# A change to a kernel

A Trainium2 kernel in raw Bass. Each change is traced through the code before it is run; then its result is given, and at the end why.

## The inputs

From the reference program:

~~~python
D_MODEL = 1024
BATCH = 1
SEQ = 1024
DEPTH = 1
D_MIX = D_MODEL
D_SGU = D_MIX // 2
SGU_GROUPS = 4
SGU_GROUP_DIM = D_SGU // SGU_GROUPS
CHUNK = 128
N_HEADS = 8
HEAD_DIM = (D_MIX - D_SGU) // N_HEADS
N_KV_HEADS = 2
GQA_GROUP = N_HEADS // N_KV_HEADS
ROT_DIM = HEAD_DIM // 4
ROPE_THETA = 500000.0
IDX_HEADS = 8
IDX_DIM = 64
TOPK_MAX = 256
Q_BLOCK = 128
D_FF = 4 * D_MODEL
EPS = 1e-6
COL_SIZES = (D_SGU, D_SGU,
             N_HEADS * HEAD_DIM,
             N_KV_HEADS * HEAD_DIM,
             N_KV_HEADS * HEAD_DIM,
             IDX_HEADS * IDX_DIM,
             IDX_DIM,
             IDX_HEADS)
D_IN = sum(COL_SIZES)
_first_inputs = first_inputs
_narrow_inputs = first_inputs
RWKV_WIDTH = D_MODEL // 2
RWKV_HEAD = 64
RWKV_HEADS = RWKV_WIDTH // RWKV_HEAD
DECAY_LORA = 64
AAA_LORA = 64
GATE_LORA = 128
LNX_EPS = 64e-5
DECAY_SCALE = math.exp(-0.5)
SSM_WIDTH = D_MODEL // 2
SSM_GROUP = 16
SSM_GROUPS = SSM_WIDTH // SSM_GROUP
SSM_STATE = 64
def setup_inputs(seed=0):
    out = dict(first_inputs(seed))
    for name, value in second_inputs(seed + 1).items():
        if name != "x":
            out[name + "_2"] = value
    return out
def setup_inputs(seed=0):
    import zlib
    import numpy as np
    out = dict(_drawn_inputs(seed))
    spreads = {}
    factors = {}
    for name, (base, spread) in spreads.items():
        noise = np.random.default_rng([zlib.crc32(name.encode()), seed]).standard_normal(out[name].shape)
        drawn = base * np.exp(spread * noise) if base else spread * noise
        out[name] = __import__('jax').numpy.asarray(drawn.astype(out[name].dtype))
    for name, factor in factors.items():
        out[name] = (out[name] * factor).astype(out[name].dtype)
    return out
~~~

## The kernel

This version passes the check below. Parts that the changes do not touch are left out, as marked.

~~~python
from contextlib import ExitStack, nullcontext
import numpy as np
import concourse.bass as bass
from concourse import mybir
P = 128
S = 1024
D = 1024
HALF = 512
KT = D // P
NT = S // P
D_SGU = 512
HEADS = 8
# ... lines 13 to 15 left out
FT = D_FF // P
# ... lines 17 to 19 left out
SHIFT_TILES = 14
# ... lines 21 to 61 left out
        self.sem = nc.alloc_semaphore(name) if ctx is None else ctx.enter_context(nc.semaphore(name))
        self.n = 0
    def at(self, count):
        return self.n + count
class Share:
    def __init__(self, of, base, every=1):
        self.sem, self.of, self.base, self.every = of.sem, of, base, every
    def at(self, count):
        return self.of.n + self.base + self.every * count
class Core:
# ... lines 72 to 75 left out
        self.psum = ctx.enter_context(nc.psum_tensor("psum", [P, 8, HALF], F32))
# ... lines 77 to 79 left out
        self.mod = self.sbuf(ctx, "mod", [P, 48])
# ... lines 81 to 89 left out
        self.acc_free = self.flag("acc_free")
# ... lines 91 to 125 left out
    def stay_busy(self, pe, bank, times):
        for _ in range(times):
            pe.matmul(self.psum[:, bank, 0:P], self.const("ident"), self.const("ident"), start=True, stop=True)
# ... lines 129 to 133 left out
        at = COL_AT[name][0] + t
        return self.cols[:, at:at + n]
    def const(self, name):
        at, n = CONST_AT[name]
        return self.consts[:, at:at + n]
class Chain:
    def __init__(self, eng, of):
        self.eng, self.of, self.n = eng, of, of.n
    def step(self, ins):
        ins.then_inc(self.of.sem, 1)
        self.n += 1
        return self.n
    def wait(self, n=None):
        self.eng.wait_ge(self.of.sem, self.n if n is None else n)
# ... lines 148 to 151 left out
    sem, value = chain
# ... lines 153 to 169 left out
def rms_norm(nc, K, ctx, src, tiles, out, gain, bias=None, add=None, size=None, eps="eps",
             side=None, store=None):
    size = size or tiles * P
    with ExitStack() as ctx:
        sq = K.sbuf(ctx, "squares", [P, 2, S])
        odd = K.sbuf(ctx, "odd_squares", [P, S])
        root = K.sbuf(ctx, "root", [P, S])
# ... lines 177 to 277 left out
def opening(nc, K, x, of, cos, sin, room, w_val):
    LATER = 2 * KT
    FIRST_BY_PE, ALTERNATE = KT + 1, 3
    psum = K.psum
    with ExitStack() as ctx:
# ... lines 283 to 286 left out
        root, angle, turns, second = (room[:, n, :] for n in (4, 5, 6, 7))
# ... lines 288 to 297 left out
        _, after = K.turn_of_ring()
        by_pe = [s for s in range(FIRST_BY_PE, LATER) if (s - FIRST_BY_PE) % 2 == 0 or s > FIRST_BY_PE + 2 * (ALTERNATE - 1)]
        by_dve = [s for s in range(LATER) if s not in by_pe]
        at = {}
# ... lines 302 to 308 left out
        with nc.Block(no_gpsimd_drain=True) as block:
# ... lines 310 to 368 left out
            def _(dve):
                c = Chain(dve, K.dve_done)
                def add_slab(i):
# ... lines 372 to 377 left out
                    else:
                        dve.wait_ge(slab_added.sem, i)
                        ins = dve.scalar_tensor_tensor(out=to, in0=w, scalar=silu_c[:, k:k + 1], in1=to,
# ... lines 381 to 421 left out
                    act.wait_ge(K.dve_done.sem, at["mod"])
# ... lines 423 to 473 left out
def rotate_and_score(nc, K, x, parts, rot, cos, sin, packed, partner, score, val, w_idx, w_val, bits):
# ... lines 475 to 477 left out
    psum = K.psum
    used0, loaded0 = K.slab_used.n + RING, [f.n for f in K.slab_loaded]
    ahead, after = K.turn_of_ring()
# ... lines 481 to 485 left out
    with ExitStack() as ctx:
# ... lines 487 to 502 left out
        def wait_used(eng, t):
            eng.wait_ge(K.slab_used.sem, used0 + t + 1)
# ... lines 505 to 514 left out
        with nc.Block(no_gpsimd_drain=True) as block:
# ... lines 516 to 656 left out
            def _(dve):
# ... lines 658 to 677 left out
                def add_mod(q):
# ... lines 679 to 689 left out
                    else:
                        dve.wait_ge(mod_added.sem, mod_added.n + q)
                        ins = dve.scalar_tensor_tensor(out=to, in0=slab, scalar=weight, in1=to, op0=ALU.mult,
                                                       op1=ALU.add)
                    ins.then_inc(mod_added.sem, 1)
                def add_head(i):
# ... lines 696 to 703 left out
                    else:
                        dve.wait_ge(score_added, i)
                        ins = dve.scalar_tensor_tensor(out=to, in0=relu(i), scalar=w, in1=to, op0=ALU.mult, op1=ALU.add)
# ... lines 707 to 742 left out
def select_and_gate(nc, K, parts, merged, score, bits, rot, found, cos, sin, packed):
    high, low = parts
    zu = merged[:, 0:4, :]
    TILES = len(SCORED)
# ... lines 747 to 752 left out
    ahead, after = K.turn_of_ring()
    assert ahead
    with ExitStack() as ctx:
# ... lines 756 to 765 left out
        count = K.sbuf(ctx, "count", [P, TILES])
# ... lines 767 to 769 left out
        step = ints("step_bits", [P, 31, TILES])
# ... lines 771 to 791 left out
        with nc.Block(no_gpsimd_drain=True) as block:
# ... lines 793 to 953 left out
            def _(pool):
# ... lines 955 to 988 left out
                def rotate_last(part):
                    rows, other = packed[turned_rows, :], partner[turned_rows, :]
                    if part == 0:
                        pool.wait_ge(rows_packed, 6 * 16 * len(LAST_ROTATED))
                        ins = pool.tensor_tensor(out=rows, in0=rows, in1=cos[turned_rows, :], op=ALU.mult)
                    elif part == 1:
                        ins = pool.tensor_tensor(out=other, in0=other, in1=sin[turned_rows, :], op=ALU.mult)
                    else:
                        pool.wait_ge(rotated, 2)
                        ins = pool.tensor_tensor(out=rows, in0=rows, in1=other, op=ALU.subtract)
# ... lines 999 to 1032 left out
            def _(dve):
# ... lines 1034 to 1075 left out
                def add_mod_bias():
# ... lines 1077 to 1081 left out
                    for first, gain in ((16, "g_post_mix"), (40, "g_post_ffn")):
                        ins = dve.tensor_tensor(out=K.mod[:, first:first + 8], in0=K.mod[:, first:first + 8],
# ... lines 1084 to 1108 left out
                for i in range(31):
# ... lines 1110 to 1116 left out
                    taken = c.step(dve.scalar_tensor_tensor(out=take[:, ours], in0=count[:, ours], scalar=TOPK - 0.5,
# ... lines 1118 to 1121 left out
                    added = add_bit(ours, bit, taken)
# ... lines 1123 to 1151 left out
def attend(nc, K, rot, val, never, found, out, gated):
# ... lines 1153 to 1165 left out
    def due(at, first, every):
        a, rest = divmod(at - first, every)
# ... lines 1168 to 1174 left out
        count, need = K.sbuf(ctx, "count", [P, 1]), K.sbuf(ctx, "ties_needed", [P, 1])
# ... lines 1176 to 1189 left out
        psum = K.psum
# ... lines 1191 to 1468 left out
def mix_and_ffn(nc, K, x_twin, room_twin, hid_twin, weights, x_from, w_up, w_down, gain, bias, first, x_dram, kept, out=None, shared_block=None):
    OUTS, MIX, PAIRS, STEPS = 4, 2 * KT, FT // 2, 56
    SLOTS, REC = 6, 7 * HALF
    x_kept, p1_kept_dram, hid_dram, s2_dram = kept
    ahead, after = K.turn_of_ring()
    assert ahead
    halves = (slice(0, HALF), slice(HALF, S))
    (x, x_operand), (room, room_operand), (hid_b, hid_operand) = x_twin, room_twin, hid_twin
    psum = K.psum
    ones = K.const("ones")
    used0, loaded0 = K.slab_used.n + RING, [f.n for f in K.slab_loaded]
    def plain(at):
        return at.bitcast(F32)
    def tiles(buf, i, n=1):
        return buf[:, i * HALF:(i + n) * HALF]
    if first:
        SQUARES = [("POOL", KT), ("DVE", KT), ("DVE", OUTS), ("DVE", OUTS), ("DVE", OUTS), ("POOL", KT), ("DVE", OUTS - 1),
                   ("PE", 1), ("PE", KT)]
        X2_0, X2_1, Y_0A, Y_1A, Y_1B, X3_1, Y_0E, Y_0L, X3_0 = range(9)
# ... lines 1488 to 1490 left out
    begin, takers, counts = [], [], {"PE": 0, "DVE": 0}
# ... lines 1492 to 1500 left out
    X3_0_SUMS = counts["PE"] - KT
# ... lines 1502 to 1514 left out
    w_landed, tiles_by, w_adds_by = [], [], []
# ... lines 1516 to 1519 left out
    made = [0]
    with ExitStack() as ctx:
# ... lines 1522 to 1525 left out
        pair_high, pair_low = pairs_operand[:, 0:KT * HALF], pairs_operand[:, KT * HALF:2 * KT * HALF]
        source = [(pair_high, pair_low), (late_operand[:, 0:KT * HALF], late_operand[:, KT * HALF:2 * KT * HALF])]
        flat_x, flat_r = (at[:].rearrange("p t s -> p (t s)") for at in (x, room))
        flat_x_operand, flat_r_operand = (at[:].rearrange("p t s -> p (t s)") for at in (x_operand, room_operand))
# ... lines 1530 to 1536 left out
        acc_down, tmp_down = flat_r[:, 6 * HALF:7 * HALF], flat_r[:, 7 * HALF:8 * HALF]
        root_o_down, root_x_down, acc_early = parts[:, 0:2 * HALF], parts[:, 2 * HALF:4 * HALF], parts[:, 4 * HALF:5 * HALF]
# ... lines 1539 to 1558 left out
        (w_rounded, w_split, pair_rounded, pair_split) = K.slab_high, K.slab_split, K.tile_high, K.tile_split
# ... lines 1560 to 1567 left out
        later_x_stored = K.shared_flag("ffn_later_x_stored")
# ... lines 1569 to 1572 left out
        SLABS, OPERANDS = MIX + PAIRS + 1, MIX + KT
# ... lines 1574 to 1579 left out
        tile_ended = Share(product, len(order))
# ... lines 1581 to 1590 left out
        added0 = added.n + (0 if first else MIX)
        def wait(eng, of, count):
            eng.wait_ge(of.sem, of.at(count))
# ... lines 1594 to 1606 left out
        def wait_used(eng, n):
            if n < MIX:
                eng.wait_ge(K.slab_used.sem, used0 + n + 1)
            elif n == MIX:
                wait_product(eng, "p1", 0)
            else:
                wait_product(eng, "p2", n - MIX - 1)
        def wait_taken(eng, j):
            who, count = takers[j]
            wait(eng, {"PE": sq_summed, "DVE": acc_added}[who], count)
        def sq_at(j):
            if first and j < begin[Y_0A]:
                return tiles(flat_r, 8 + j % 2)
            if first and begin[X3_1] <= j < begin[Y_0E]:
                return tiles(pairs, 8 + j - begin[X3_1])
            return sq_down[j % 4]
        def taken_first(j):
# ... lines 1624 to 1627 left out
            deep = 2 if first and j < begin[Y_0A] else 4
# ... lines 1629 to 1639 left out
        def residual(h, t):
            return x[:, t, halves[h]]
        NORMED, AHEAD = OPERANDS + 5 + STEPS, SLABS + 2 * PAIRS + STEPS
        def next_high(h, t):
            return x_operand[:, t, halves[h]]
        def next_low(h, t):
# ... lines 1646 to 1653 stand in the diff
                def load(n):
                    slot = n % RING
                    wait(sp, w_split, n - RING + 1)
# ... lines 1657 to 1664 left out
                def keep_x(h):
                    if first:
                        wait(sp, added, KT * (h + 1))
                    else:
                        wait(sp, added, KT * (h + 1))
                    sp.dma_start(x_kept[:, :, halves[h]], x[:, :, halves[h]]).then_inc(x_stored.sem, 16)
# ... lines 1671 to 1781 left out
                for n in range(STEPS):
                    if 4 <= n + 3 < STEPS:
                        load_w(n + 3)
                    if n + 4 < STEPS:
# ... lines 1786 to 1791 left out
                    if n == 54 and not first:
                        for t in range(OUTS):
# ... lines 1794 to 1806 stand in the diff
                        wait(sp, scaled, t + 1)
                        sp.dma_start(out[:, t, halves[1]], tiles(written[1], t)).then_inc(K.store_done.sem, 16)
                    for t in range(KT):
                        wait(sp, scaled, KT + t + 1)
                        sp.dma_start(out[:, t, halves[0]], tiles(written[0], t)).then_inc(K.store_done.sem, 16)
                    wait(sp, K.store_done, 32 * KT)
            @block.tensor
            def _(pe):
                def sum_of(bank, of, begins=True, ends=True):
                    return pe.matmul(psum[:, bank, :], ones, of, start=begins, stop=ends)
                def mix(half, t, inside=None):
                    i = half * KT + t
                    wait(pe, w_split, i + 1)
                    if i >= 3:
                        wait(pe, mix_squared if first else added, i - 2)
                    for k in range(KT):
                        if t == 0:
                            wait(pe, pair_split, half * KT + k + 1)
# ... lines 1825 to 1832 left out
                def mix_first_two():
# ... lines 1834 to 1836 left out
                    def terms_of_high(i, ks, w, opens=False):
                        for k in ks:
                            if i == 0 and opens:
                                wait(pe, pair_rounded, k + 1)
                            term(i, k, w, high, start=opens and k == 0)
                    def terms_of_low(i, ks):
                        for k in ks:
                            if i == 0:
                                wait(pe, pair_split, k + 1)
# ... lines 1846 to 1865 left out
                def sum_joined(bank, of, count):
                    wait(pe, squares_joined, count)
                    sum_of(bank, of).then_inc(sq_summed.sem, 1)
# ... lines 1869 to 1871 left out
                def sum_squares(bank, group, begins=True, idle=0):
                    many = SQUARES[group][1]
                    for i in range(many):
                        j = begin[group] + i
                        K.stay_busy(pe, 4, idle)
                        wait(pe, sq_made, j + 1)
                        sum_of(bank, sq_at(j), begins=begins and i == 0, ends=i == many - 1).then_inc(sq_summed.sem, 1)
# ... lines 1879 to 1884 left out
                def early(what, m):
                    w_at, k0, slab = (HALF, 0, m) if what == "p1" else (0, KT // 2, m + 1)
                    w = w_high(slab), w_low(slab)
                    for k in range(OUTS):
                        if what == "p1" and m == 0:
                            pe.wait_ge(pair_split.sem, split0 + k + 1)
                        if what == "p2" and m == 0:
                            pe.wait_ge(pair_split.sem, split0 + OUTS + k + 1)
# ... lines 1893 to 1903 left out
                def down(what, n, u):
                    whi, wlo, hhi, hlo = sets[n % 2]
                    last = steps[n + 1][0] != what if n + 1 < STEPS else True
                    if what == "p65":
                        for slot, base, opens in ((1, 0, False), (0, OUTS, u == 0)):
                            for t in range(OUTS):
                                if slot == 0 and u == 0:
                                    wait(pe, c_added, t + 1)
                                pass_over(psum[:, base + t, :], (whi, wlo), slot * HALF + t * P, (hhi, hlo), slot, opens,
                                          u == PAIRS - 1, slot == 1).then_inc(tile_ended.sem, 1)
                        return
# ... lines 1915 to 1920 stand in the diff
                            wait(pe, y_kept, 2 * OUTS + t + 1)
                        if what == "p3" and u == 0:
# ... lines 1923 to 1926 left out
                        mm.then_inc(tile_ended.sem, 1)
                K.stay_busy(pe, 0, 2)
                mix_first_two()
                for i in range(2, MIX):
                    if i == KT:
                        mix(1, 0, lambda: sum_given(0))
                    elif first and i == 13:
                        mix(1, i - KT, lambda: sum_joined(0, tiles(o, 0), KT - 1))
# ... lines 1935 to 1972 left out
                for n, (what, u) in enumerate(steps):
# ... lines 1974 to 1983 left out
                    if n == 51:
                        wait(pe, c_added, 3 * OUTS)
# ... lines 1986 to 1997 stand in the diff
                def square(j, of):
                    if taken_first(j) is not None:
                        wait_taken(act, taken_first(j))
                    act.activation(sq_at(j), of, ACT.Square).then_inc(sq_made.sem, 1)
                logs = []
                def load_log_table(n):
                    act.activation(K.silu_c[:, n:n + 1], K.col("eps"), ACT.Ln)
                def log_of(to, bank):
                    logs.append(to)
                    act.activation(to, psum[:, bank, :], ACT.Ln, scale=1.0 / D, bias=K.col("eps")).then_inc(log_made.sem, 1)
                def root_of(to):
                    wait(act, log_made, len(logs))
                    act.activation(to, to, ACT.Exp, scale=-0.5).then_inc(root_made.sem, 1)
                def root(which):
                    log_of(*which)
                    root_of(which[0])
                def round_normed(h, t, count):
                    wait(act, h_made, 2 * KT + count + 1)
                    act.activation(next_high(h, t), hid_b[:, 2 * t + h, :], ACT.Copy).then_inc(pair_rounded.sem, 1)
                def round_source(half, k):
                    act.activation(tiles(source[half][0], k), room[:, k, halves[half]], ACT.Copy).then_inc(pair_rounded.sem, 1)
# ... lines 2019 to 2023 left out
                def square_output(i):
# ... lines 2025 to 2031 left out
                    else:
                        wait(act, added, i + 1)
                        of = residual(half, t)
                    act.activation(tiles(stage, i % 2), of, ACT.Square).then_inc(mix_squared.sem, 1)
                def square_first_x(t):
                    act.wait_ge(added.sem, added0 + t + 1)
                    act.activation(tiles(o, t), residual(0, t), ACT.Square).then_inc(sq_made.sem, 1)
# ... lines 2039 to 2242 left out
                for n in range(STEPS):
# ... lines 2244 to 2256 left out
                    if 43 <= n < 47:
# ... lines 2258 to 2262 left out
                        square(begin[Y_1A] + t, tiles(y22, t) if first else residual(1, OUTS + t))
                    if n == 49:
                        for t in range(OUTS):
                            wait(act, c_added, 2 * OUTS + t + 1)
                            square(begin[Y_1B] + t, tiles(y12, t) if first else residual(1, t))
                    if n == 50:
                        load_log_table(3)
                    if n == 51:
                        wait(act, summed, 4 if first else 3)
                        root(((root_o_down if first else root_x_down)[:, halves[1]], 4))
                    if first and n >= 52:
                        for t in {52: (0,), 53: (1, 2), 54: (3, 4), 55: (5, 6, 7)}[n]:
                            square_x(X3_1, 1, t, 2 * KT + t + 1)
                if first:
                    for t in range(OUTS):
                        wait(act, tile_ended, tiles_by[STEPS - 2] + t + 1)
# ... lines 2279 to 2297 stand in the diff
                        round_normed(0, t, KT + t)
                else:
                    for t in range(OUTS):
                        wait(act, c_added, 3 * OUTS + t + 1)
                        square(begin[Y_0E] + t, residual(0, OUTS + t))
                        if t == 1:
                            load_log_table(2)
                    wait(act, sq_summed, counts["PE"])
                    root((root_x_down[:, halves[0]], 6))
            @block.gpsimd
            def _(pool):
# ... lines 2309 to 2326 left out
                def join_squares(group, of, before):
                    for t in range(1, KT):
                        wait(pool, sq_made, begin[group] + t + 1)
# ... lines 2330 to 2335 stand in the diff
                    if m < PAIRS:
                        store_p1(m)
# ... lines 2338 to 2340 left out
                    store_record(i)
                for k in range(PAIRS):
# ... lines 2343 to 2348 stand in the diff
                    return dve.tensor_tensor(out=low, in0=of, in1=plain(high), op=ALU.subtract)
                def split_w(n):
# ... lines 2351 to 2355 left out
                def rest_of_w(n):
                    wait(dve, w_rounded, n + 1)
                    rest(w_high(n), w_low(n), K.ring[:, n % RING, :]).then_inc(w_split.sem, 1)
                def wait_root(count):
                    wait(dve, root_made, count)
# ... lines 2361 to 2364 left out
                def step(ins):
                    made[0] += 1
                    ins.then_inc(tmp_made.sem, 1)
                def add_scaled(h, t, of, column, count, tmp, root_o, op=ALU.add):
# ... lines 2369 to 2371 left out
                    wait(dve, tmp_made, made[0])
                    to = residual(h, t)
                    dve.tensor_tensor(out=to, in0=to, in1=tmp, op=op).then_inc(added.sem, 1)
                    last_read[:] = [added, added0 - added.n + count + 1]
                def add_square(group, i, to, opens):
                    j = begin[group] + i
                    wait(dve, sq_made, j + 1)
                    if opens:
                        dve.tensor_copy(to, sq_at(j)).then_inc(acc_added.sem, 1)
                    else:
                        wait(dve, acc_added, takers[j][1] - 1)
                        dve.tensor_tensor(out=to, in0=to, in1=sq_at(j), op=ALU.add).then_inc(acc_added.sem, 1)
                def rest_of_source(half, k):
                    high, low = source[half]
                    wait(dve, pair_rounded, half * KT + k + 1)
                    rest(tiles(high, k), tiles(low, k), room[:, k, halves[half]]).then_inc(pair_split.sem, 1)
# ... lines 2388 to 2417 left out
                def rest_of_first_h(k):
# ... lines 2419 to 2421 left out
                    if bias is None:
                        ins = dve.tensor_tensor(out=low, in0=of, in1=high, op=ALU.subtract)
                    else:
                        ins = dve.scalar_tensor_tensor(out=low, in0=of, scalar=bias(k), in1=high, op0=ALU.add, op1=ALU.subtract)
# ... lines 2426 to 2430 left out
                def make_term(of, a, b, sign=None):
                    if sign is None:
                        ins = dve.tensor_tensor(out=wide(of[2]), in0=a, in1=b, op=ALU.subtract)
                    else:
                        ins = dve.scalar_tensor_tensor(out=wide(of[2]), in0=a, scalar=-1.0, in1=b, op0=ALU.mult, op1=ALU.subtract)
# ... lines 2436 to 2512 left out
                def output_of(h, t):
                    if h == 0 and t >= OUTS:
                        return psum[:, t - OUTS, :]
                    return tiles((y11, (y12, y22)[t // OUTS])[h], t % OUTS)
                def add_second(h, t, count):
                    add_scaled(h, t, output_of(h, t), 40, count, tmp_down, root_o_down, ALU.add if t < OUTS else ALU.subtract)
# ... lines 2519 to 2629 left out
                for n in range(STEPS):
# ... lines 2631 to 2670 left out
                    if n == 49:
                        for t in range(OUTS):
                            add_square(Y_1B, t, acc_down, False)
# ... lines 2674 to 2677 left out
                    if first and n >= 51:
                        for t in {51: (0,), 52: (1, 2), 53: (3, 4), 54: (5, 6), 55: (7,)}[n]:
                            add_second(1, t, 2 * KT + t)
# ... lines 2681 to 2685 left out
                    if n + 2 < STEPS:
                        add_down_weights(n + 2)
                if first:
                    def normed(half, t):
# ... lines 2690 to 2721 stand in the diff
                        add_output(residual(0, OUTS + t), residual(0, OUTS + t), t, ALU.subtract)
                        if 1 <= t <= 2:
                            add_square(Y_0E, t - 1, acc_early, False)
                    wait(dve, dw_split, STEPS)
# ... lines 2726 to 2728 left out
    for f, many in ((w_rounded, AHEAD + (2 if first else 0)), (w_split, AHEAD + (2 if first else 0)),
                    (pair_rounded, NORMED + (2 * KT if first else 0)), (pair_split, NORMED + (2 * KT if first else 0)),
                    (product, len(order) + tiles_by[-1]), (kept_by_act, 3 * PAIRS + 3 * OUTS), (relus_done, 4 * PAIRS),
                    (hidden_made, 4 * PAIRS), (h_made, (4 if first else 2) * KT), (h_shifted, 2 * KT if first else 0), (t_made, 4), (x_stored, 32),
                    (w_added_up, 3 * PAIRS + w_adds_by[-1]), (seeded, PAIRS), (c_made, 2 * PAIRS + (3 if first else 4) * OUTS), (t_hid, 3 * PAIRS),
                    (early_added, 0 if first else 3 * OUTS),
# ... lines 2735 to 2741 stand in the diff
        f.n += many
    for n in range(SLABS):
        K.slab_loaded[n % RING].n += 16 if n < MIX else 32
# ... lines 2745 to 2748 left out
    for b, f in enumerate(weights_in):
        f.n += (16 * PAIRS if b < 2 else 0) + w_landed[max(range(b, STEPS, 3))]
    for b, f in enumerate(hidden_in):
        f.n += 16 * (PAIRS // 2) + 16 * len(range(b, STEPS, 4))
    if not first:
        K.store_done.n += 32 * KT
    return ahead_of_next
# ... lines 2756 to 2764 left out
def shift_and_features(nc, K, h, parts, parts_dram, decay_dram, gate_dram, mag, s5_dram, w_ahead, block):
# ... lines 2766 to 2768 left out
    N = SHIFT_TILES + GATE_TILES
    psum = K.psum
    used0, loaded0 = K.slab_used.n + RING, [f.n for f in K.slab_loaded]
    high0, split0, tile0 = K.slab_high.n - 2, K.slab_split.n - 2, K.tile_split.n - 2 * KT
    free0, mixed0, load0 = K.acc_free.n + 2, K.posted.n + 2, K.load_done.n
    pe_sem, act_sem, dve_sem = K.pe_done.sem, K.act_done.sem, K.dve_done.sem
# ... lines 2775 to 2780 stand in the diff
    for j in range(WT):
        PE_EVENTS += [("rates", j, 0)] + ([("bonus", j - 1)] if j else []) + [("rates", j, 1), ("sums", j)]
# ... lines 2783 to 2796 left out
    with ExitStack() as ctx:
# ... lines 2798 to 2808 left out
        M, B = SSM_TILES, BLOCK
        dt, are, small, em, theta, turns, cos, sin, half, t0, t1, nr, ar, ai, rden, cr, ci = (
            buf(n, (P, M)) for n in (
                "dt", "are", "dt_are", "expm1", "theta", "theta_turns", "cos_theta", "sin_theta", "sin_half", "s5_t0",
                "s5_t1", "nr", "abar_re", "abar_im", "rden", "coef_re", "coef_im"))
# ... lines 2814 to 2822 left out
        rest = flat[:, 2 * M * P + 2 * M * PW * 16:]
# ... lines 2824 to 2834 left out
        made = {}
# ... lines 2836 to 2852 left out
        def at(g):
            return slice(g * HALF, (g + 1) * HALF)
        def rkv(j, g):
            base = 1 + 3 * (j % 2)
            return [zm[:, base + i, at(g)] for i in range(3)]
# ... lines 2858 to 2864 stand in the diff
            eng.wait_ge(K.posted.sem, mixed0 + n + 1)
        def steps_of(n):
            j, i = (n - 4) // 3, (n - 4) % 3
            return (j, i) if n >= 4 and j < WT else (None, None)
        with nullcontext():
            @block.vector
            def _(dve):
                c = Chain(dve, K.dve_done)
                def done(event, ins):
                    assert c.step(ins) == dve_at[event]
# ... lines 2875 to 2881 stand in the diff
                    t, to = SHIFT_ORDER[n], zm[:, room_of(n), 1:S]
                    dve.wait_ge(K.acc_free.sem, free0 + n + 1)
# ... lines 2884 to 2899 left out
                    done(("before", j, g), dve.tensor_tensor(out=tmp[:, g, :], in0=run[:, g, :], in1=rate[:, g, :],
                                                             op=ALU.subtract))
# ... lines 2902 to 3117 left out
            def _(sp):
# ... lines 3119 to 3177 left out
                for n in range(N):
# ... lines 3179 to 3190 left out
                    if n >= SHIFT_TILES:
                        t = n - SHIFT_TILES
                        sp.wait_ge(K.acc_free.sem, free0 + n + 1)
# ... lines 3194 to 3199 left out
                    if n == 25:
                        sp.wait_ge(dve_sem, made["q"])
# ... lines 3202 to 3206 left out
                    if n == N - 1:
                        sp.wait_ge(dve_sem, made["table"])
# ... lines 3209 to 3215 left out
                sp.wait_ge(decay_stored.sem, decay_stored.n + 32 * WT)
            @block.tensor
            def _(pe):
# ... lines 3219 to 3228 stand in the diff
                        cols = slice(k * P, (k + 1) * P)
                        for m, (w, x) in enumerate(((w_high, high), (w_high, low), (w_low, high))):
# ... lines 3231 to 3234 left out
                def part_of_half(n, g, k):
                    cols = slice(k * P, (k + 1) * P)
                    whi, wlo = w_ahead[n]
# ... lines 3238 to 3240 left out
                    if g == 0 and k == KT - 1:
                        mm.then_inc(K.slab_used.sem, 1)
                def first_two():
# ... lines 3244 to 3249 stand in the diff
                            if k:
                                part_of_half(1, g, k - 1)
                def gate_lora(j, g):
# ... lines 3253 to 3255 left out
                    c.step(pe.matmul(psum[:, bank, :], up[:, 1, j * P:(j + 1) * P], zm[:, 4, at(g)], start=True, stop=True))
                def rates(j, g):
# ... lines 3258 to 3261 left out
                    c.step(pe.matmul(psum[:, 5, :], up[64:128, 0, cols], zm[64:128, 0, at(g)], start=True, stop=True))
# ... lines 3263 to 3276 left out
                def turn_win(o):
                    pe.wait_ge(dve_sem, made["win", o])
# ... lines 3279 to 3284 left out
                def lags(g):
                    pe.wait_ge(dve_sem, made["q"])
# ... lines 3287 to 3294 left out
                for n in range(N):
# ... lines 3296 to 3300 left out
                    if n in (25, 26):
                        lags(n - 25)
# ... lines 3303 to 3308 stand in the diff
                                gate_lora(j, g)
                    j, i = (n - 3) // 3, (n - 3) % 3
# ... lines 3311 to 3320 left out
            def _(act):
                c = Chain(act, K.act_done)
                def done(event, ins):
                    assert c.step(ins) == act_at[event]
                def keep(n):
                    wait_used(act, n)
                    if n < SHIFT_TILES:
# ... lines 3328 to 3333 left out
                        act.activation(zm[:, room_of(n), :], banks(n), ACT.Identity, scale=one_less[:, t:t + 1]) \
                            .then_inc(K.acc_free.sem, 1)
                    else:
# ... lines 3337 to 3343 left out
                        act.activation(stage(t), banks(n), ACT.Sigmoid).then_inc(K.acc_free.sem, 1)
# ... lines 3345 to 3360 left out
                    act.wait_ge(dve_sem, dve_at["before", j, g])
# ... lines 3362 to 3439 left out
def rwkv_chunks(nc, K, parts_dram, con, decay, y, bonus, gate, room, more_room, u_tokens, u_dram, block, w_parts):
    H, LEVELS = HEADS, 4
    TURNS = 4
    with ExitStack() as ctx:
# ... lines 3444 to 3485 left out
        idle = buf("idle", (P, 3))
        log_of_eps = buf("log_of_eps", (P, 1))
        psum = K.psum
# ... lines 3489 to 3513 left out
        with nullcontext():
# ... lines 3515 to 3788 left out
            def _(act):
# ... lines 3790 to 3839 left out
                def load_log_table():
                    act.activation(log_of_eps[:], K.col("lnx_eps"), ACT.Ln)
# ... lines 3842 to 3888 left out
            def _(dve):
# ... lines 3890 to 3953 left out
                def make_rho(n):
                    dve.wait_ge(maps_ready, n + 1)
                    for c in range(2):
                        ins = dve.tensor_tensor(out=rho[:, c], in0=bank_heads(4 + c, P)[:, :, 0:CH],
                                                in1=parts[:, n % 2, RHO, :, chunk(c)], op=ALU.add)
                    ins.then_inc(rho_made, 1)
                def make_y(n):
                    dve.wait_ge(inside_copied, 2 * n + 2)
                    dve.wait_ge(y_ready, n + 1)
                    for c in range(2):
                        at = y[:, :, n * P + c * CH:n * P + (c + 1) * CH]
                        ins = dve.tensor_tensor(out=at, in0=bank_heads(5)[:, c * WT:(c + 1) * WT, :], in1=at, op=ALU.add)
                    ins.then_inc(y_made, 1)
                def scale_y(n):
                    dve.wait_ge(rooted, n + 1)
                    dve.wait_ge(squared, n + 1)
                    for j in range(WT):
                        at = y[:, j, tokens(n)]
                        ins = dve.scalar_tensor_tensor(out=at, in0=at, scalar=K.col("lnx_w", j),
# ... lines 3973 to 4037 left out
            def _(pool):
# ... lines 4039 to 4054 left out
                def decays(n):
                    if n:
                        pool.wait_ge(m_made, n)
                    for c in range(2):
                        ins = pool.tensor_tensor(
# ... lines 4060 to 4083 left out
PW = BLOCK + 1
# ... lines 4085 to 4088 left out
    ahead, after = K.turn_of_ring()
# ... lines 4090 to 4166 left out
def rwkv_output(nc, K, out, y, parts, w_parts, g_a, gate_dram, s5, s5_dram, u_dram, last_tile, block):
# ... lines 4168 to 4171 left out
    psum = K.psum
    used0, loaded0 = K.slab_used.n + RING, [f.n for f in K.slab_loaded]
    high0, split0, tile0, xhigh0 = K.slab_high.n, K.slab_split.n, K.tile_split.n, K.tile_high.n
    free0, gated0, load0, pool0 = K.acc_free.n + 2, K.posted.n + 2, K.load_done.n, K.pool_done.n
    ahead, after = K.turn_of_ring()
# ... lines 4177 to 4179 left out
    squared, normed, var_copied = (last_tile[n] for n in ("squared", "normed", "var_copied"))
# ... lines 4181 to 4200 left out
        def wait_used(eng, n):
            eng.wait_ge(K.slab_used.sem, used0 + n + 1)
# ... lines 4203 to 4312 left out
def ssm_blocks(nc, K, s5, u, y, block):
    mag, table, q, win_t, toeplitz = s5
    N, B, QUADS = SSM_TILES, BLOCK, SSM_TILES // 4
    psum = K.psum
    with ExitStack() as ctx:
# ... lines 4318 to 4322 left out
        idle = K.sbuf(ctx, "idle", [P, 1])
# ... lines 4324 to 4326 left out
        at, last_four = {}, {"outputs_ready": out_ready, "y_made": y_made}
# ... lines 4328 to 4475 left out
def combine(nc, K, ya, yb, ys, gate, gate_dram, last_four, block):
# ... lines 4477 to 4483 left out
    psum = K.psum
    weights = [K.dram["w_glu"][n // 2 + KT * (n % 2)] for n in range(N)]
    ahead, after = K.turn_of_ring()
# ... lines 4487 to 4489 left out
    def halves(x):
# ... lines 4491 to 4622 left out
def build(nc, dram):
    with ExitStack() as ctx:
        K = Core(nc, ctx, dram)
        full, narrow = KT * P, WT * P
        K.ring_order = [
            (dram["w_ada"], full), ([dram["w_rot"][t] for t in ROT_ORDER], full), (dram["w_v"], full),
            (dram["w_out"], full), ([dram["w_shift"][t] for t in SHIFT_ORDER], full), (dram["w_u2"], full),
            (dram["w_rwkv_proj"], narrow), ([dram["w_glu"][n // 2 + KT * (n % 2)] for n in range(2 * KT)], narrow),
            (dram["w_out2"], full),
        ]
        K.passing = []
# ... lines 4634 to 4659 left out
        with ExitStack() as mid:
            x2 = K.twin(mid, "x2", [P, KT, S])
            o, o_operand = K.twin(mid, "o", [P, FT // 2, HALF])
            w_ahead = mix_and_ffn(nc, K, x2, (merged, merged_operand), (o, o_operand), dram["w_out"], x_t, dram["w_ff1"], dram["w_ff2"], lambda t: K.mod[:, 32 + t:33 + t],
# ... lines 4664 to 4678 left out
        with ExitStack() as sm:
            y = K.sbuf(sm, "y", [P, WT, S])
            with ExitStack() as rw:
                M = SSM_TILES
# ... lines 4683 to 4724 left out
        at, n = CONST_AT[name]
# ... lines 4726 to 4779 left out
        at = R_AT[name][0] + i * m.shape[1]
# ... lines 4781 to 4811 left out
def kernel(**inputs):
# ... lines 4813 to 4816 left out
    dram = {k[3:]: nc.dram_tensor(k, a.shape, mybir.dt.from_np(a.dtype), kind="ExternalInput").ap()
            for k, a in arrays.items()}
    name, shape = _OUT
    dram["out"] = nc.dram_tensor(name, shape, F32, kind="ExternalOutput").ap()
# ... lines 4821 to 4823 left out
~~~

## The check

Each version is built for the chip and then run in the instruction-level simulator with its race detector on. The run must end, and the outputs must be finite and agree with the reference within bounds. A version can fail by a data race, a semaphore race, a deadlock, NaN or inf, wrong values, a read of memory that it has not written, or a refusal by the build. The simulator fills memory that was never written with NaN and refuses most reads of bytes that still belong to an earlier tile. The race detector takes semaphore waits and drains, with what follows from them, as order. Queue order serves between TensorE's matmuls and transposes, except in the row-tile case below; on another engine it does not order a compute instruction's write after an earlier compute instruction's read, whatever the distance. It also counts as data races, when nothing orders them, two engines on one PSUM bank and 32-partition quadrant, reads included; two matmuls from different row tiles of one tiling mode into one bank and quadrant; and two Pool instructions in which different Q7 cores both read or both write the same 16 partitions, the cores being counted from each operand's start partition. A wait on an engine's compute instruction covers its earlier compute instructions. Most reads of SBUF or PSUM bytes last written under another tensor's name are refused, padding included.

## Change 1, to the kernel above

~~~diff
--- before.py
+++ after.py
@@ -1646,8 +1646,16 @@
             return hid_operand[:, 2 * t + h, :]
         def next_w(n):
             at = slice(n * KT * P, (n + 1) * KT * P)
-            return pair_high[:, 0:4 * HALF][:, at], pair_high[:, 4 * HALF:8 * HALF][:, at]
-        ahead_of_next = [next_w(n) for n in range(2)] if first else None
+            return flat_r_operand[:, 8 * HALF:12 * HALF][:, at], flat_r_operand[:, 12 * HALF:16 * HALF][:, at]
+        FIRST_NORMED = 4
+        second_tmp = (tmp_down, acc_down)
+        squares_before = sq_made.n
+        def close_last_sum(pe):
+            for t in range(KT):
+                K.stay_busy(pe, 6, 2)
+                pe.wait_ge(sq_made.sem, squares_before + begin[X3_0] + t + 1)
+                pe.matmul(psum[:, 4, :], ones, sq_at(begin[X3_0] + t), start=t == 0, stop=t == KT - 1).then_inc(sq_summed.sem, 1)
+        ahead_of_next = ([next_w(n) for n in range(2)], FIRST_NORMED, close_last_sum) if first else None
         with nc.Block(no_gpsimd_drain=True) if shared_block is None else nullcontext(shared_block) as block:
             @block.sync
             def _(sp):
@@ -1794,13 +1802,14 @@
                             wait(sp, scaled, t + 1)
                             sp.dma_start(out[:, t, halves[1]], tiles(written[1], t)).then_inc(K.store_done.sem, 16)
                 if first:
-                    sp.wait_ge(added.sem, added0 + 3 * KT)
-                    sp.dma_start(x_dram[:, :, halves[1]], x[:, :, halves[1]]).then_inc(later_x_stored.sem, 16)
+                    for t in range(KT):
+                        sp.wait_ge(added.sem, added0 + 2 * KT + t + 1)
+                        sp.dma_start(x_dram[:, t, halves[1]], x[:, t, halves[1]]).then_inc(later_x_stored.sem, 16)
                     for t in range(KT):
                         sp.wait_ge(added.sem, added0 + 3 * KT + t + 1)
                         sp.dma_start(x_dram[:, t, halves[0]], x[:, t, halves[0]]).then_inc(stored.sem, 16)
                     wait(sp, stored, 16 * KT)
-                    wait(sp, later_x_stored, 16)
+                    wait(sp, later_x_stored, 16 * KT)
                     wait(sp, sq_summed, counts["PE"])
                 else:
                     for t in range(OUTS, KT):
@@ -1915,6 +1924,8 @@
                     base, opens = {"p1": (0, u == 0), "p2": (OUTS, u == 0), "p7": (0, False), "p4": (0, False),
                                    "p3": (OUTS, False)}[what]
                     for t in range(OUTS):
+                        if first and n == STEPS - 1 and t == OUTS - 1:
+                            sum_joined(5, sq_at(begin[X3_1]), 2 * (KT - 1))
                         if what == "p7" and u == 0:
                             wait(pe, y_kept, OUTS + t + 1)
                         if what == "p4" and u == 0:
@@ -1986,12 +1997,8 @@
                         sum_acc(4, acc_down, (KT if first else 0) + 3 * OUTS)
                     down(what, n, u)
                 wait(pe, acc_added, counts["DVE"])
-                if first:
-                    sum_joined(5, sq_at(begin[X3_1]), 2 * (KT - 1))
                 sum_of(6, acc_early, ends=False)
                 sum_squares(6, Y_0L, begins=False)
-                if first:
-                    sum_squares(7, X3_0, idle=2)
             @block.scalar
             def _(act):
                 relus = [0]
@@ -2279,19 +2286,25 @@
                         square(begin[Y_0E] + t, psum[:, t, :])
                         if t == 2:
                             load_log_table(0)
+                    wait(act, sq_summed, X3_0_SUMS - 1)
+                    log_of(root_x_down[:, halves[1]], 5)
                     wait(act, sq_summed, X3_0_SUMS)
-                    root((root_o_down[:, halves[0]], 6))
+                    log_of(root_o_down[:, halves[0]], 6)
+                    root_of(root_x_down[:, halves[1]])
+                    root_of(root_o_down[:, halves[0]])
+                    wait(act, later_x_stored, 16 * KT)
+                    for t in range(FIRST_NORMED):
+                        round_normed(1, t, t)
                     for t in range(KT):
                         square_x(X3_0, 0, t, 3 * KT + t + 1)
-                        if t == 1:
-                            root((root_x_down[:, halves[1]], 5))
-                    wait(act, later_x_stored, 16)
-                    for t in range(KT):
+                        if t == 5:
+                            load_log_table(0)
+                    for t in range(FIRST_NORMED, KT):
                         round_normed(1, t, t)
-                        if t == 3:
+                        if t == 5:
                             wait(act, sq_summed, X3_0_SUMS + KT)
-                            log_of(root_x_down[:, halves[0]], 7)
-                        if t == 5:
+                            log_of(root_x_down[:, halves[0]], 4)
+                        if t == 6:
                             root_of(root_x_down[:, halves[0]])
                     wait(act, stored, 16 * KT)
                     for t in range(KT):
@@ -2330,6 +2343,16 @@
                         if t > 1:
                             wait(pool, squares_joined, before + t - 1)
                         pool.tensor_tensor(out=of[0], in0=of[0], in1=of[t], op=ALU.add).then_inc(squares_joined.sem, 1)
+                def rest_of_normed(half, t, count):
+                    pool.wait_ge(pair_rounded.sem, pair_rounded.at(NORMED + count + 1))
+                    pool.tensor_tensor(out=next_low(half, t), in0=hid_b[:, 2 * t + half, :], in1=plain(next_high(half, t)),
+                                       op=ALU.subtract).then_inc(pair_split.sem, 1)
+                def add_odd_second(t):
+                    wait(pool, tmp_made, 3 * KT + t + 1)
+                    pool.wait_ge(added.sem, added0 + 3 * KT + t)
+                    to = residual(0, t)
+                    pool.tensor_tensor(out=to, in0=to, in1=second_tmp[1], op=ALU.add if t < OUTS else ALU.subtract) \
+                        .then_inc(added.sem, 1)
                 if first:
                     join_squares(X2_0, [tiles(o, t) for t in range(KT)], 0)
                 for m in range(PAIRS + 2):
@@ -2343,6 +2366,14 @@
                     store_s2(16 + k)
                 if first:
                     join_squares(X3_1, [sq_at(begin[X3_1] + t) for t in range(KT)], KT - 1)
+                    for t in range(FIRST_NORMED):
+                        rest_of_normed(1, t, t)
+                    for t in range(1, KT, 2):
+                        add_odd_second(t)
+                    for t in range(FIRST_NORMED, KT):
+                        rest_of_normed(1, t, t)
+                    for t in range(KT):
+                        rest_of_normed(0, t, KT + t)
             @block.vector
             def _(dve):
                 def rest(high, low, of):
@@ -2690,32 +2721,44 @@
                         dve.scalar_tensor_tensor(out=hid_b[:, 2 * t + half, :], in0=residual(half, t), scalar=out(t),
                                                  in1=root_x_down[:, halves[half]], op0=ALU.mult, op1=ALU.mult) \
                             .then_inc(h_made.sem, 1)
-                    def rest_of_normed(half, t, count):
-                        dve.wait_ge(pair_rounded.sem, pair_rounded.at(NORMED + count + 1))
-                        rest(next_high(half, t), next_low(half, t), hid_b[:, 2 * t + half, :]).then_inc(pair_split.sem, 1)
+                    def scale_second(t):
+                        if t >= 2:
+                            dve.wait_ge(added.sem, added0 + 3 * KT + t - 1)
+                        step(dve.scalar_tensor_tensor(out=second_tmp[t % 2], in0=output_of(0, t), scalar=K.mod[:, 40 + t:41 + t],
+                                                      in1=root_o_down[:, halves[0]], op0=ALU.mult, op1=ALU.mult))
+                        assert made[0] == 3 * KT + t + 1
+                    def add_even_second(t):
+                        wait(dve, tmp_made, 3 * KT + t + 1)
+                        dve.wait_ge(added.sem, added0 + 3 * KT + t)
+                        to = residual(0, t)
+                        dve.tensor_tensor(out=to, in0=to, in1=second_tmp[0], op=ALU.add if t < OUTS else ALU.subtract) \
+                            .then_inc(added.sem, 1)
                     def split_next_w(n):
                         high, low = next_w(n)
                         dve.wait_ge(K.slab_loaded[n].sem, loaded_next[n] + 16)
                         dve.tensor_copy(high, K.ring[:, n, :]).then_inc(w_rounded.sem, 1)
                         wait(dve, w_rounded, AHEAD + n + 1)
                         rest(high, low, K.ring[:, n, :]).then_inc(w_split.sem, 1)
+                    wait(dve, tile_ended, tiles_by[STEPS - 2])
+                    split_next_w(0)
                     for t in range(OUTS - 1):
                         add_square(Y_0E, t, acc_early, False)
-                    wait(dve, tile_ended, tiles_by[STEPS - 1])
-                    split_next_w(0)
                     split_next_w(1)
-                    wait_root(6)
-                    for t in range(KT):
-                        add_second(0, t, 3 * KT + t)
                     wait(dve, dw_split, STEPS)
                     wait(dve, dh_split, STEPS)
-                    for half, root_at in ((1, 7), (0, 8)):
-                        wait_root(root_at)
-                        for t in range(KT + 1):
-                            if t < KT:
-                                normed(half, t)
-                            if t:
-                                rest_of_normed(half, t - 1, (1 - half) * KT + t - 1)
+                    wait_root(6)
+                    for t in range(FIRST_NORMED):
+                        normed(1, t)
+                    wait_root(7)
+                    for t in range(0, KT, 2):
+                        scale_second(t)
+                        add_even_second(t)
+                        scale_second(t + 1)
+                    for t in range(FIRST_NORMED, KT):
+                        normed(1, t)
+                    wait_root(8)
+                    for t in range(KT):
+                        normed(0, t)
                 else:
                     for t in range(OUTS):
                         wait(dve, tile_ended, tiles_by[STEPS - 2] + t + 1)
@@ -2735,7 +2778,7 @@
                     (sq_made, len(takers)), (acc_added, counts["DVE"]), (sq_summed, counts["PE"]), (tmp_made, made[0]),
                     (summed, 4 if first else 3), (root_made, 8 if first else 4), (log_made, 8 if first else 4),
                     (added, 4 * KT if first else MIX), (stored, 16 * KT if first else 0),
-                    (later_x_stored, 16 if first else 0),
+                    (later_x_stored, 16 * KT if first else 0),
                     (squares_joined, 2 * (KT - 1) if first else 0),
                     (scaled, 0 if first else 2 * KT), (mix_squared, MIX), (mix_added, MIX), (residual_late, 16),
                     (K.load_done, 16 * (1 + KT)), (K.slab_used, MIX)):
@@ -2775,6 +2818,7 @@
     pe0, act0, dve0 = K.pe_done.n, K.act_done.n, K.dve_done.n
     ahead, after = K.turn_of_ring()
     assert ahead
+    w_ahead, begun, close_last_sum = w_ahead
     PE_EVENTS = [("gate", j, g) for j in range(WT) for g in range(2)]
     ACT_EVENTS = ["gate_in", "decay_in"] + [("gate", j, g) for j in range(WT) for g in range(2)]
     DVE_EVENTS = ["one_less"]
@@ -2858,7 +2902,8 @@
         def stage(t):
             return zm[:, t % 2, :]
         def banks(n):
-            return psum[:, 2 * (n % 2):2 * (n % 2) + 2, :]
+            at = 4 + 2 * n if n < 2 else 2 * (n % 2)
+            return psum[:, at:at + 2, :]
         def wait_used(eng, n):
             eng.wait_ge(K.slab_used.sem, used0 + n + 1)
         def wait_mixed(eng, n):
@@ -2875,7 +2920,8 @@
                     c.wait()
                 def split_w(n):
                     dve.wait_ge(K.slab_loaded[n % RING].sem, loaded0[n % RING] + 16 * (n // RING + 1))
-                    wait_used(dve, n - 2)
+                    if n >= 4:
+                        wait_used(dve, n - 2)
                     split(dve, (K.slab_high.sem, high0 + n + 1), K.ring[:, n % RING, :], w_high[:, n % 2, :],
                           w_low[:, n % 2, :]).then_inc(K.slab_split.sem, 1)
                 def mix(n):
@@ -3219,10 +3265,10 @@
                 c = Chain(pe, K.pe_done)
                 def product(n, inside=None):
                     pe.wait_ge(K.slab_split.sem, split0 + n + 1)
-                    if n < SHIFT_TILES + 2:
+                    if n >= SHIFT_TILES + 2:
+                        pe.wait_ge(K.acc_free.sem, free0 + n - 1)
+                    elif n >= 4:
                         wait_mixed(pe, n - 2)
-                    else:
-                        pe.wait_ge(K.acc_free.sem, free0 + n - 1)
                     for k in range(KT):
                         if k == KT // 2 and inside:
                             inside()
@@ -3244,6 +3290,8 @@
                     pe.wait_ge(K.slab_split.sem, split0 + 2)
                     for g in (1, 0):
                         for k in range(KT + 1):
+                            if g == 1 and k == begun:
+                                close_last_sum(pe)
                             if k < KT:
                                 pe.wait_ge(K.tile_split.sem, tile0 + (1 - g) * KT + k + 1)
                                 part_of_half(0, g, k)
@@ -3303,6 +3351,7 @@
                     if n == 2:
                         pe.wait_ge(K.load_done.sem, load0 + 32)
                         pe.wait_ge(act_sem, act_at["decay_in"])
+                        wait_mixed(pe, 1)
                     if n in (2, 3):
                         for j in (2 * n - 4, 2 * n - 3):
                             for g in range(2):
~~~

### Trace

1. Hunks in order.
 - `next_w` moves from `pair_high` to `flat_r_operand` 8..16 HALF. `FIRST_NORMED = 4`, `second_tmp` and `close_last_sum` are new, and a triple is handed on.
 - SP stores x half 1 as eight DMAs, so `later_x_stored` ends at 16*KT.
 - PE `sum_joined(5, ...)` moves before tile 3 of the last step. The X3_0 sum leaves this function.
 - ACT swaps the two roots, rounds four tiles early and moves the last log from bank 7 to bank 4.
 - Pool gains `rest_of_normed` and the odd residual adds. DVE loses both and splits the next weights earlier.
 - The next phase unpacks the triple and puts banks(0) at 4,5 and banks(1) at 6,7. It drops waits for n=2,3, calls `close_last_sum` at k=4 of g=1, and adds `wait_mixed(pe, 1)` at n=2.

2. `next_w` ranges. Slab 0 takes flat_r 8..10 and 12..14 HALF; slab 1 takes 10..12 and 14..16.
 - `split_next_w(0)` waits for `tiles_by[STEPS - 2]`. ACT uses the same base plus t+1 for the last step's tiles, so the base covers steps through 54.
 - Could step 55 still read these bytes? `split_next_w(1)` follows only three Y_0E squares, so tile 3 of step 55 may be running.
 - Step 55 reads `sets[1]`, whose definition is left out. The old location in `pair_high` needed the wait for step 55, which fits set 1 in pairs and set 0 here. No printed line contradicts that, but it remains the unproved place.

3. Early joined sum. PE stops before tile 3 of step 55 until squares_joined is 14.
 - Pool needs the eight X3_1 squares. ACT makes the last at n=55 from `added`, and DVE issues `add_second(1, 7)` at n=55.
 - The printed parts of that chain need no tile 3 of step 55. The last step's tiles are in banks 0..3, since `output_of(0, t)` for t>=4 reads `psum[:, t - OUTS, :]`. Bank 5 is apart.
 - PE sum counts are X2_0 joined 1, X3_1 joined 2, Y_0L 3, then 4..11. X3_0_SUMS is 3, so ACT's waits at 2 and 3 match banks 5 and 6.

4. Roots. Logs 6 and 7 are issued, then `root_of` x half 1 (root 6), then o half 0 (root 7). DVE runs `normed(1, 0..3)` after `wait_root(6)` and scales after `wait_root(7)`, so the swap is followed on both sides. Root 8 is x half 0. `load_log_table(0)` appears twice on one column; `root_of` waits on log_made in between, which covers the first write.

5. Rounding into x half 1. `next_high(1, t)` overwrites residual bytes. ACT waits for `later_x_stored` 16*KT, the full total of eight DMAs, so no partial count is trusted, as the Trainium skill's DMA page demands. It also waits `h_made` per tile, which orders DVE's read. Pool then subtracts in place in hid after pair_rounded. Operands are SBUF at equal start partitions, so Pool touches no PSUM and its cores keep their own rows.

6. Alternating adds. Base B = added0+3KT.
 - t=0: DVE scales into tmp_down (tmp_made 25) and waits added B; the add gives B+1.
 - t=1: DVE scales into acc_down (26). Pool waits 26 and B+1; the add gives B+2.
 - t=2: the scale waits B+1 and the add waits B+2. t=3: the scale waits B+2, so Pool's read of acc_down is finished.
 - t=7: the scale waits B+6 and Pool adds at B+7, giving B+8. Each level of `added` has one possible incrementer.
 - First reuse of tmp_down after `add_second(1, 7)`: root 6 follows the X3_1 squares, which waited on that add. acc_down was read for the bank 4 sum, and root 5 came after it.
 - `made[0]` is asserted at 3*KT+t+1, and the calls run in order 0..7.

7. Does the handed-on sum hang? PE at g=1 does k=0..3 on tile_split 1..4, which Pool supplies first. Then `close_last_sum` waits sq_made per t.
 - ACT has rounded four tiles and squares t=0..7. From t=4 each slot waits for PE's sum, which PE is making. Pool's odd adds follow its four subtractions.
 - Afterwards ACT rounds 4 and 5, waits X3_0_SUMS+KT = 11 and takes the log of bank 4. PE has eleven.
 - PE's k=4 needs Pool's fifth subtraction, fed by DVE `normed(1, 4)` after the adds. No cycle is found.
 - `squares_before` is taken before `f.n += many`, so the late emission still uses the right base.
 - SP in the first function waits `counts["PE"]`, met only by the next function's PE code. That needs one shared block; the call's last arguments are left out. The per-tile waits in `first_two` suit such sharing.

8. PSUM after the move.
 - g=1 writes banks 5 and 7. ACT's logs of 5 and 6 precede every rounding, and tile_split follows from rounding, so both banks and `stay_busy` on 6 are ordered.
 - Bank 4 gets the sum. g=0 writes it only after tile_split 9, which follows root 8 and so the log of bank 4.
 - n=2 writes banks 0,1 without a `wait_mixed` or `acc_free` wait. DVE reads them in `scale_second(4)` and (5). The closing sum waits on squares of all adds, so those reads are over. n=3 on 2,3 goes the same way.
 - n=4 returns to 0,1 and waits mixed 2; n=5 waits mixed 3.
 - Rates use banks 4 and 5 and gates use omitted banks. `wait_mixed(pe, 1)` covers mix(0) and mix(1), and so the reads of 4..7.

9. Could that new wait deadlock against `split_w(4)`, which needs product 2 used? Fourteen shift tiles are two plus three times four, and `steps_of` starts at n=4. The first two therefore appear to be the lora inputs behind `gate_in` and `decay_in`. PE already waited for `decay_in` there, which would need these mixes, so the wait seems to add little. The DVE loop order is left out.

10. Dropped `wait_used` for n=2,3. These write `w_high` slots 0 and 1 for the first time, while products 0 and 1 read `w_ahead` elsewhere. DVE reaches them after `wait_root(8)`, hence after the closing sum has read its square slots. Whether `w_high` or `zm` shares bytes with the room buffer is decided in omitted lines.

11. Weighing. Counts, roots, bank reuse and the DVE/Pool alternation all close on printed waits. The remaining risks are the bytes of flat_r 8..16 against step 55 and later buffers, and the block sharing. The riskiest new access is PE's bank 4 sum read by ACT and then overwritten at g=0, closed by `pe.wait_ge(K.tile_split.sem, tile0 + (1 - g) * KT + k + 1)`. The forecast is that the version passes.

Verdict before the run: it passes the check (chance of passing: 72 in 100).

### Result

The version passed the check. It also gave the right result on a Trainium2 chip.

## Why change 1 passed

A near version deadlocked:

~~~text
DeadlockException: Deadlock detected!
simulate(): machine quiescent with 61 timeline(s) still parked — deadlock:
  core 0 I-10506: parked on SemWait { wait: SyncWait { sync_type: semaphore, id: 153, ant_name: Some("ffn_square_summed"), wait_mode: sem_ge_imm, wait_value: Some(4), wait_reg: None }, receive_overhead_ns: 8 }
  core 0 I-10769: parked on SemWait { wait: SyncWait { sync_type: semaphore, id: 108, ant_name: Some("tile_high"), wait_mode: sem_ge_imm, wait_value: Some(98), wait_reg: None }, receive_overhead_ns: 35 }
[cut]
~~~

From that version to this one:

~~~diff
--- before.py
+++ after.py
@@ -1650,8 +1650,9 @@
         FIRST_NORMED = 4
         second_tmp = (tmp_down, acc_down)
+        squares_before = sq_made.n
         def close_last_sum(pe):
             for t in range(KT):
                 K.stay_busy(pe, 6, 2)
-                wait(pe, sq_made, begin[X3_0] + t + 1)
+                pe.wait_ge(sq_made.sem, squares_before + begin[X3_0] + t + 1)
                 pe.matmul(psum[:, 4, :], ones, sq_at(begin[X3_0] + t), start=t == 0, stop=t == KT - 1).then_inc(sq_summed.sem, 1)
         ahead_of_next = ([next_w(n) for n in range(2)], FIRST_NORMED, close_last_sum) if first else None
~~~

The easiest place to break is the sum that moved out of the function that owns its semaphores. In the code, `at` returns `self.n + count` when the wait is emitted. `close_last_sum` is emitted later, from `first_two()`, after `f.n += many` has added `len(takers)` to `sq_made.n`.

`squares_before = sq_made.n` is taken before that loop, so PE waits for this call's own X3_0 squares. The near version's `wait(pe, sq_made, begin[X3_0] + t + 1)` read the advanced base and asked for `len(takers)` too many.

Its run shows the result. PE cannot make the first X3_0 sum, so `sq_summed` stays at 3. ACT has four square slots. It parks on `ffn_square_summed` at 4, likely before its fifth X3_0 square, which must wait for the first sum. The `tile_high` wait at 98 is likely Pool's `rest_of_normed`, waiting for a rounding that ACT issues only after those squares. The message names no engine, and the base of `tile_high` is not printed.

With the right base, ACT's first four squares need no new sum. Each PE sum then frees a slot, and the eighth brings `sq_summed` to 11 for the bank 4 log. The rule comes from the code. The message shows what follows when the base is late.

The trace in hindsight. The forecast was right. Step 7 decided it: the base is taken before `f.n += many`, "so the late emission still uses the right base". The near message's value 4 agrees with three sums before X3_0. 

The result settles the doubts of steps 2, 7, 9 and 10 for this version: the new weight bytes against the last step, the shared block, the added `wait_mixed(pe, 1)`, and the first writes of `w_high`. Those steps rested on left-out lines: `sets`, the call's last arguments, the DVE loop order and the buffer layout. Step 9 also guessed the role of the first two tiles. Step 11 named the bank 4 overwrite as the riskiest access, while the near version broke at the semaphore base of step 7.

To carry over. When a change hands a closure with semaphore waits to a later phase, check at which moment each base count is read: a helper that adds the running `n` at emission asks for too much once the owner has advanced it.
